# A change to a kernel

A Trainium2 kernel in raw Bass. Each change is traced through the code before it is run; then its result is given, and at the end why.

## The inputs

From the reference program:

~~~python
D_MODEL = 1024
BATCH = 1
SEQ = 512
DEPTH = 1
CHUNK = 64
Q_BLOCK = 128
ROPE_THETA = 500000.0
EPS = 1e-6
NEG = -1e30
MLA_HEADS = 8
MLA_Q_LORA = 384
MLA_KV_LORA = 256
MLA_NOPE = 64
MLA_ROPE = 32
MLA_V = 64
DSA_HEADS = 8
DSA_HEAD_DIM = 64
DSA_ROT = DSA_HEAD_DIM // 4
IDX_HEADS = 8
IDX_DIM = 64
IDX_ROT = IDX_DIM // 4
DSA_TOPK_MAX = 256
N_GROUPS = 8
EXPERTS_PER_GROUP = 4
N_EXPERTS = N_GROUPS * EXPERTS_PER_GROUP
EXPERT_FF = 256
TOPK_IN_GROUP = 2
IN_SIZES = (
    MLA_Q_LORA,
    MLA_KV_LORA,
    MLA_ROPE,
    DSA_HEADS * DSA_HEAD_DIM,
    DSA_HEADS * DSA_HEAD_DIM,
    DSA_HEADS * DSA_HEAD_DIM,
    IDX_HEADS * IDX_DIM,
    IDX_DIM,
    IDX_HEADS,
    D_MODEL,
    D_MODEL,
)
IN_WIDTH = sum(IN_SIZES)
DEPTH_2 = 2
HEAD_DIM = 128
ROT_DIM = HEAD_DIM // 4
DIL_PAIRS = ((128, 1), (512, 4), (2048, 16))
N_GROUPS_2 = len(DIL_PAIRS)
A_HEADS = D_MODEL // HEAD_DIM
A_WIDTH = A_HEADS * HEAD_DIM
A_QKV = N_GROUPS_2 * A_WIDTH
B_KEY = 128
B_VAL = 128
def setup_inputs(seed=0):
    out = dict(first_inputs(seed))
    for name, value in second_inputs(seed + 1).items():
        if name != "x":
            out[name + "_2"] = value
    return out
def setup_inputs(seed=0):
    import zlib
    import numpy as np
    out = dict(_drawn_inputs(seed))
    spreads = {}
    factors = {'mla_q_norm_g': 3.529,
     'mla_kv_norm_g': 2.89,
     'b_router_group': 4.009,
     'b_router_expert': 4.466,
     'q_gain_a_2': 8.0,
     'k_gain_a_2': 8.0,
     'mem_norm_gain_2': 8.0,
     'mem_q_gain_2': 8.0,
     'mem_k_gain_2': 8.0,
     'o_gain_b_2': 8.0}
    for name, (base, spread) in spreads.items():
        noise = np.random.default_rng([zlib.crc32(name.encode()), seed]).standard_normal(out[name].shape)
        drawn = base * np.exp(spread * noise) if base else spread * noise
        out[name] = __import__('jax').numpy.asarray(drawn.astype(out[name].dtype))
    for name, factor in factors.items():
        out[name] = (out[name] * factor).astype(out[name].dtype)
    return out
~~~

## The kernel

This version passes the check below. Parts that the changes do not touch are left out, as marked.

~~~python
from contextlib import ExitStack
import numpy as np
import concourse.bass as bass
from concourse import mybir
F32 = mybir.dt.float32
F32R = mybir.dt.float32r
I32 = mybir.dt.int32
ALU = mybir.AluOpType
ACT = mybir.ActivationFunctionType
AX = mybir.AxisListType
P = 128
T, D = 512, 1024
NT, KD = T // P, D // P
EPS = 1e-6
NEG = -1e30
LOW = -3e38
GONE = -3.4e38
THETA = 500000.0
RAW, SPL = 6, 4
PIECE = 1024
H8 = 8
TOPK = min(256, T // 4)
NGRP, EPG, FF = 8, 4, 256
# ... lines 24 to 75 left out
def build(nc, A, out):
    ctx = ExitStack()
    with ctx:
        def sb(name, shape, dt=F32):
            return ctx.enter_context(nc.sbuf_tensor(name, shape, dt))
        sems = {}
        def S(name):
            if name not in sems:
                sems[name] = ctx.enter_context(nc.semaphore(name))
            return sems[name]
# ... lines 86 to 98 left out
        pb = ctx.enter_context(nc.psum_tensor("pb", [P, 8, 512], F32))
        ACC = [pb[:, i, :] for i in range(4)]
        TP = [pb[:, 4 + i, :] for i in range(2)]
        SC = [pb[:, 6 + i, :] for i in range(2)]
# ... lines 103 to 141 left out
        chunks = []
        CH = {}
        def chunk(name, srcs, n, at, k, per, nt=NT, mem=False, order=None):
            first = len(pieces)
# ... lines 146 to 223 left out
        TPU, ntp = {}, [0]
# ... lines 225 to 248 left out
            tpu(f"fl{hh}", 4)
        for c in range(3):
            tpu(f"y1{c}", 4)
        AU, nau = {}, 0
# ... lines 253 to 258 stand in the diff
        piece_used = S("piece_used")
        acc_ready = S("acc_ready")
        acc_free = [S(f"acc_free{t}") for t in range(NT)]
        tp_ready = S("tp_ready")
# ... lines 263 to 269 stand in the diff
        top[0] = phase0 + 4096
        qk_tok = take(3072, NT, H8, 96)
        qaT = take(4096, H8, T)
        kaT = take(4096, H8, T)
        v_a = take(2048, NT, 512)
# ... lines 275 to 286 left out
        o_tokb = qkvb[:, :, 0:512]
        y_pos = a0 + 8480 + 4096 + 2048 + 512
        y1 = view(y_pos, 4096, NT, D)
        gb = [view(a0 + 12576, 2048, NT, 512),
              view(a0 + 8480, 2048, NT, 512)]
# ... lines 292 to 298 stand in the diff
        kidup = work2[:, 2048:2560].rearrange("p (t c) -> p t c", t=NT)
        ropetmp2 = work2[:, 0:3072]
        wi_s = stat(32).rearrange("p (t h) -> p t h", t=NT)
        max8 = stat(8)
        def norm_cols(n):
# ... lines 304 to 313 left out
        att_mx, att_nm, att_l, att_rl = stat(12), stat(4), stat(4), stat(4)
        w_slot = lambda buf, p, i: buf[:, i, 0:slot_cols(p)]
        def mla_unit(i):
            h, qt = i // NT, i % NT
            kw = P * (qt + 1)
            return dict(q=qaT[0:96, h, qt * P:qt * P + P], k=kaT[0:96, h, 0:kw], mask=cmask[:, 512 - kw:512], scale=96 ** -0.5,
# ... lines 320 to 326 stand in the diff
            return dict(q=qkbT[r0:r0 + 64, h // 2, qt * P:qt * P + P], k=qkbT[r0:r0 + 64, 4 + h // 2, 0:kw], mask=mask, scale=0.125,
                        kw=kw, v=[qkvb[:, b, 1024 + 64 * h:1088 + 64 * h] for b in range(qt + 1)],
                        dv=64, o=o_tokb[:, qt, 64 * h:64 * h + 64], sb=s_sb2, pt=pt2)
        top[0] = a0 + 4096
        c_moe = take(C_MOE - C_BASE)
        before, iota_g, iota_s, iota_p = (const(k, c_moe, C_BASE) for k in ("before", "iota_g", "iota_s", "iota_p"))
# ... lines 333 to 446 left out
        def mem_unit(i):
            h, qt = i // NT, i % NT
            return dict(q=qmT[:, h, qt * P:qt * P + P], k=kmT[:, h, :], mask=None, scale=HD ** -0.5, kw=MEM,
                        v=[vm[:, b, P * h:P * h + P] for b in range(2)], dv=P,
                        o=mix[:, qt, 1024 + P * h:1152 + P * h], sb=ms_sb, pt=mpt)
        def dil_unit(hd, r):
# ... lines 453 to 455 left out
            return dict(s=[(DS[0], q(0), kT[:, b, 0, :], wmask[:, (3 - r) * P:(7 - r) * P], sc(0)),
# ... lines 457 to 459 left out
                        o=mix[:, r, P * hd:P * hd + P], U=AU["dil"] + NT * hd + r)
        DS = [SC[0], SC[1][:, 0:P], SC[1][:, P:2 * P]]
        D_OUT = SC[1][:, 2 * P:3 * P]
        def attention_step(i):
            return ("scores", "probs", "output")[i % 3], i // 3
        AHEAD = 3
        LOOK = 3
# ... lines 467 to 472 stand in the diff
            return ACC[u % 4][:, 0:n]
        block = ctx.enter_context(nc.Block())
        @block.sync
        def _(sp):
# ... lines 477 to 512 left out
        def wait_acc(eng, j, t):
            c = chunks[j]
            if t == c["nt"] - 1:
                eng.wait_ge(piece_used, c["first"] + c["count"])
            else:
                eng.wait_ge(acc_ready, readies[j] + t + 1)
        def wait_tp_read(eng, name, n):
            for par in range(2):
                last = max(u for u in range(TPU[name], TPU[name] + n) if u % 2 == par) if n > 1 or TPU[name] % 2 == par else None
                if last is not None:
                    eng.wait_ge(tp_free[par], last // 2 + 1)
        def wait_used(eng, name):
            eng.wait_ge(piece_used, chunks[CH[name]]["first"] + chunks[CH[name]]["count"])
        def wait_read(eng, name, t):
            eng.wait_ge(acc_free[t], bank_uses[CH[name]][t] + 1)
# ... lines 528 to 535 left out
            def link(ins):
                chain[0] += 1
                ins.then_inc(S("pool_step"), 1)
                pool.wait_ge(S("pool_step"), chain[0])
# ... lines 540 to 662 left out
        def _(act):
            his = [0]
            def feed(p):
                if p >= NP:
                    return
                act.wait_ge(raw_in[p % RAW], 96 * (p // RAW + 1))
                if p >= SPL:
                    act.wait_ge(piece_used, p - SPL + 1)
                act.activation(w_slot(whi, p, p % SPL), w_slot(wraw, p, p % RAW), ACT.Copy).then_inc(hi_done, 1)
# ... lines 672 to 674 left out
            def after(j):
                feed(chunks[j]["first"] + chunks[j]["count"] - 1 + SPL)
            def evac(name, dst, func=ACT.Copy, scale=1.0):
                j = CH[name]
                during(j)
                for t in range(chunks[j]["nt"]):
                    wait_acc(act, j, t)
                    src = ACC[t][:, 0:chunks[j]["n"]]
                    d = dst(t)
                    if len(d.shape) == 3:
                        src = src.rearrange("p (h c) -> p h c", h=d.shape[1])
                    act.activation(d, src, func, scale=scale).then_inc(acc_free[t], 1)
                after(j)
            def hi(name, i, dst, src, gain=None):
                act.wait_ge(tp_ready, TPU[name] + i + 1)
                act.activation(dst, src, ACT.Copy, scale=1.0 if gain is None else gain).then_inc(act_hi, 1)
            def tcopy(name, i, dst, src, scale=1.0):
                u = TPU[name] + i
                act.wait_ge(tp_ready, u + 1)
                act.activation(dst, src, ACT.Copy, scale=scale).then_inc(tp_free[u % 2], 1)
            def tb(name, i):
                return TP[(TPU[name] + i) % 2]
            def sumsq(src, junk, ss, name, t):
                if t:
                    act.wait_ge(norm_ss, so_far(name, 1, t))
                act.activation(junk, src, ACT.Square, accum_out=ss).then_inc(norm_ss, 1)
# ... lines 701 to 703 left out
            def attention(name, unit, n):
                U0 = AU[name]
                def out_of_psum(i):
                    u = unit(i)
                    U = U0 + i
                    act.wait_ge(att_o, U + 1)
                    act.wait_ge(att_r, U + 1)
                    act.activation(u["o"], SC[U % 2][:, 0:u["dv"]], ACT.Copy, scale=att_rl[:, U % 4:U % 4 + 1]
                                   ).then_inc(att_done, 1)
                def exponentials(i):
                    u = unit(i)
                    U = U0 + i
                    act.wait_ge(att_m, U + 1)
                    s = u["sb"][U % len(u["sb"])][:, 0:u["kw"]]
                    masked = u["mask"] is not None
                    act.activation(s, s if masked else scores_out(U, u["kw"]), ACT.Exp, bias=att_nm[:, U % 4:U % 4 + 1],
                                   scale=1.0 if masked else u["scale"],
                                   accum_out=att_l[:, U % 4:U % 4 + 1]).then_inc(att_p, 1)
                for i in range(n + 2):
                    if i < n:
# ... lines 724 to 729 stand in the diff
                        act.wait_ge(head_red, so_far(name, 3, t))
                    wait_read(act, chunk, t)
                    act.activation(sq, tok[:, t, :], ACT.Square).then_inc(head_sq, 1)
                root(name, dst)
# ... lines 734 to 763 left out
            def gate_out(l, c, tmp):
                j = CH[f"gate{l}{THIRDS[l][c]}"]
                for t in range(NT):
                    n = NT * c + t
                    wait_acc(act, j, t)
                    if l == 1 and c < 2:
                        act.activation(ACC[t], ACC[t], ACT.Silu).then_inc(S("silu_in"), 1)
# ... lines 771 to 773 left out
                    act.activation(tmp[n % len(tmp)], ACC[t][:, :], ACT.Silu).then_inc(acc_free[t], 1)
# ... lines 775 to 796 left out
            for name, c0, w in (("cq", 0, 384), ("ckv", 384, 256)):
                for t in range(NT):
                    act.wait_ge(acc_free[t], 2)
# ... lines 800 to 814 left out
            attention("mla", mla_unit, 32)
# ... lines 816 to 818 left out
            for name, tok, c0 in (("idx0", idx, 0), ("idx1", idx, 292), ("qkvb0", qkvb, 0), ("qkvb1", qkvb, 512),
                                  ("qkvb2", qkvb, 1024)):
                evac(name, lambda t: tok[:, t, c0:c0 + chunks[CH[name]]["n"]])
# ... lines 822 to 824 left out
            for i in range(8):
                tcopy("qkb", i, qkbT[:, i, :], tb("qkb", i))
            for n in range(24):
                kw = P * (n // 8 + 2)
                act.wait_ge(S("idx_mm"), n + 1)
# ... lines 830 to 843 stand in the diff
            for i in range(2):
                during(CH[f"ob{i}"])
                after(CH[f"ob{i}"])
            wait_used(act, "gb1")
            for k in range(KD):
                hi("y", k, AT_hi[:, k, :], tb("y", k))
            for i in range(2):
                during(CH[f"out{i}"])
                after(CH[f"out{i}"])
# ... lines 853 to 858 left out
            for t in range(NT):
                act.wait_ge(norm_xs, so_far("ffn", 2, t + 1))
                act.activation(xs_hi[:, t, :], bigt[:, t, :], ACT.Copy).then_inc(S("xs_hi"), 1)
            act.wait_ge(S("rt_exp"), 1)
            act.activation(r_e, r_d, ACT.Exp).then_inc(S("rt_exp_done"), 1)
            memory_squares(0, gen_sil.rearrange("p a b -> p (a b)"))
            act.wait_ge(S("rt_exp"), 2)
            act.activation(r_e2, r_d2, ACT.Exp).then_inc(S("rt_exp_done"), 1)
            act.wait_ge(S("key_mm"), 1)
            act.activation(keyrow, ACC[2], ACT.Copy).then_inc(S("key_row"), 1)
            act.wait_ge(S("rt_comb"), 1)
            act.activation(comb_s[:, :, 0:4], comb4, ACT.Copy).then_inc(S("comb_hi"), 1)
            memory_root(0)
            def feed_in(g, j):
# ... lines 873 to 877 left out
                act.activation(whi[:, p % SPL, :], wraw[:, p % RAW, :], ACT.Copy).then_inc(hi_done, 1)
# ... lines 879 to 881 left out
            def gathered(g, i):
                act.wait_ge(tp_ready, g * 2 + (TPU["moe"] + i + 1))
                for k in range(4):
                    r = act.activation(xg_hi[:, 4 * i + k, :], TP[i][:, k * P:k * P + P], ACT.Copy,
                                       scale=g_ffn[:, 4 * i + k:4 * i + k + 1])
                r.then_inc(act_hi, 1)
            def silu(g, e):
                act.wait_ge(piece_used, g * PPG + (P_MOE + piece_of["gu", e, 3] + 1))
                act.wait_ge(S("hid_done"), g * EPG + (e + 1))
                act.activation(sg_sb[e % 2], ACC[e % 2][:, 0:FF], ACT.Silu).then_inc(S("silu"), 1)
            def hidden_hi(g, e):
                act.wait_ge(S("hd_t"), g * EPG + (e + 1))
                act.activation(hd_hi[e % 2], SC[e % 2][:, 0:FF], ACT.Copy).then_inc(S("hd_hi"), 1)
# ... lines 895 to 898 left out
            def group(g, last):
# ... lines 900 to 916 left out
                for n in range(2):
                    act.activation(y_hi[:, 512 * n:512 * n + 512], ACC[2 + n], ACT.Copy).then_inc(S("y_hi"), 1)
# ... lines 919 to 946 left out
            for hd in range(9):
                for i in range(12):
                    step, r = attention_step(i)
                    if hd:
                        u = dil_unit(hd - 1, r)
                        U = u["U"]
# ... lines 953 to 1068 left out
        def _(dve):
            chain, los = [0], [0]
            def link(ins):
                chain[0] += 1
                ins.then_inc(S("dve_step"), 1)
                dve.wait_ge(S("dve_step"), chain[0])
            def feed(p):
                if p >= NP or lo_by_pool(p):
                    return
                dve.wait_ge(hi_done, p + 1)
                dve.tensor_tensor(w_slot(wlo, p, p % SPL), w_slot(wraw, p, p % RAW), w_slot(whi, p, p % SPL).bitcast(F32),
                                  ALU.subtract).then_inc(lo_done[p % SPL], 1)
# ... lines 1081 to 1083 left out
            def after(j):
                feed(chunks[j]["first"] + chunks[j]["count"] - 1 + SPL)
            def flow(name):
                during(CH[name])
                after(CH[name])
            def lo(name, i, dst, src, hi, gain=None):
# ... lines 1090 to 1096 left out
                r.then_inc(tp_free[u % 2], 1)
# ... lines 1098 to 1122 left out
            def attention(name, unit, n):
                U0 = AU[name]
                def maxima(i):
                    u, U = unit(i), U0 + i
                    r, kw = U % 4, u["kw"]
                    nm, mx = att_nm[:, r:r + 1], att_mx[:, 3 * r:3 * r + 1]
                    dve.wait_ge(att_s, U + 1)
                    if u["mask"] is None:
                        link(dve.tensor_reduce(mx, scores_out(U, kw), AX.X, ALU.max))
                        dve.tensor_scalar(nm, mx, -u["scale"], None, ALU.mult).then_inc(att_m, 1)
                    else:
                        link(dve.tensor_tensor_reduce(u["sb"][U % len(u["sb"])][:, 0:kw], scores_out(U, kw), u["mask"], u["scale"],
                                                      LOW, ALU.add, ALU.max, mx))
                        dve.tensor_scalar(nm, mx, -1.0, None, ALU.mult).then_inc(att_m, 1)
                for i in range(LOOK):
                    maxima(i)
                for i in range(n):
                    u, U = unit(i), U0 + i
                    if i + LOOK < n:
                        maxima(i + LOOK)
                    pt = u["pt"][i % len(u["pt"])]
                    if i >= len(u["pt"]):
                        dve.wait_ge(att_o, U - len(u["pt"]) + 1)
                    tu = TPU[name] + i
                    dve.wait_ge(tp_ready, tu + 1)
# ... lines 1148 to 1153 stand in the diff
                for t in range(NT):
                    wait_acc(dve, j, t)
                    d = dst(t)
                    dve.tensor_tensor(d, ACC[t][:, :], d, ALU.add).then_inc(acc_free[t], 1)
                after(j)
# ... lines 1159 to 1163 left out
            def memory_stage(l, rows, scaled, place):
                name = f"n{l + 2}"
                row_norm(name, NT, D, rows, dst=scaled)
                flow(f"mkv{l}0")
# ... lines 1168 to 1170 left out
                head_norm(f"km{l}", km_tok, 2, mg[l][:, P:2 * P], msq)
                flow(f"qm{l}")
                head_norm(f"qm{l}", qm_tok, NT, mg[l][:, 0:P], msq)
                flow(f"mkv{l}1")
                attention(f"mat{l}", mem_unit, 16)
# ... lines 1176 to 1182 stand in the diff
                        dve.wait_ge(S("silu_in"), NT * c + t + 1)
                        dve.tensor_tensor(m, m, ACC[t], ALU.mult).then_inc(acc_free[t], 1)
                        continue
                    wait_read(dve, f"gate{l}{i}", t)
                    dve.tensor_tensor(m, m, tmp[(NT * c + t) % len(tmp)], ALU.mult).then_inc(S(f"gated{l}"), 1)
# ... lines 1188 to 1226 left out
            for name in ("idx0", "idx1", "qkvb0", "qkvb1", "qkvb2"):
                flow(name)
            dve.wait_ge(S("b_rot"), 2)
            dve.wait_ge(tp_ready, TPU["ki"] + 1)
            for n in range(24):
                qt, h = 1 + n // 8, n % 8
                kw = P * (qt + 1)
                sc, w = score[:, qt - 1, 0:kw], wi_s[:, qt, h:h + 1]
                dve.wait_ge(S("idx_relu"), n + 1)
                if h == 0:
                    dve.tensor_scalar(sc, rel[n % 2][:, 0:kw], w, None, ALU.mult).then_inc(S("idx_add"), 1)
                else:
                    dve.wait_ge(S("idx_add"), n)
                    dve.scalar_tensor_tensor(sc, rel[n % 2][:, 0:kw], w, sc, ALU.mult, ALU.add).then_inc(S("idx_add"), 1)
# ... lines 1241 to 1246 stand in the diff
                    qt, r = 1 + n // ROUNDS, n % ROUNDS
                    kw = P * (qt + 1)
                    sc, left = score[:, qt - 1, 0:kw], tk[:, 0:kw]
                    src = left if r else sc
                    link(dve.max(max8, src))
                    link(dve.match_replace(left, max8, src, GONE))
# ... lines 1253 to 1263 stand in the diff
                            wait_read(dve, "g" + name[1:], t)
# ... lines 1265 to 1275 stand in the diff
                j = CH[f"ob{i}"]
                during(j)
# ... lines 1278 to 1283 stand in the diff
                    y = y1[:, t, 512 * i:512 * i + 512]
                    wait_read(dve, f"ob{i}", t)
                    dve.tensor_tensor(y, y, gb[i][:, t, :], ALU.add).then_inc(S("y_sum"), 1)
                after(j)
            for k in range(KD):
# ... lines 1289 to 1297 left out
            link(dve.tensor_tensor(lg, ACC[0][:, 0:NT * 40].rearrange("p (t c) -> p t c", t=NT), rows(b_rt, 40), ALU.add))
# ... lines 1299 to 1366 left out
            def gathered(g, i):
# ... lines 1368 to 1371 left out
                r.then_inc(tp_free[i], 1)
# ... lines 1373 to 1483 left out
            for hd in range(9):
                for i in range(12):
                    step, r = attention_step(i)
                    if hd:
                        u = dil_unit(hd - 1, r)
                        U = u["U"]
# ... lines 1490 to 1578 left out
            for hh in range(2):
# ... lines 1580 to 1584 left out
                for i in range(4):
                    H = 4 * hh + i
# ... lines 1587 to 1618 left out
                def collect(m):
# ... lines 1620 to 1624 left out
                    if i == 0:
                        mask = lmask[:, 7, :].bitcast(I32).unsqueeze(1).broadcast_to([P, NT, P])
                        dve.copy_predicated(diag, mask, src).then_inc(S("gl_c"), 1)
                    elif i <= 7:
                        half = 1 << i - 1
                        mask = halves(lmask[:, i - 1, :], half)[1].bitcast(I32).unsqueeze(1).broadcast_to([P, NT, 64 // half, half])
# ... lines 1631 to 1639 left out
                first, end = 36 * hh, 36 * hh + 36
# ... lines 1641 to 1647 left out
                for n in range(first, end):
# ... lines 1649 to 1652 left out
                    H = n // 9
# ... lines 1654 to 1675 left out
        def _(pe):
            PASSES = lambda ah, al, bh, bl: ((ah, bh), (ah, bl), (al, bh))
            def project_piece(name, i):
                for t in range(chunks[CH[name]]["nt"]):
                    project_tile(name, i, t)
            def project_tile(name, i, t):
                j = CH[name]
                c = chunks[j]
                n, per, nt = c["n"], c["per"], c["nt"]
                p = c["first"] + i
                if t == 0:
                    pe.wait_ge(lo_done[p % SPL], p // SPL + 1)
                if i == 0 and bank_uses[j][t]:
                    pe.wait_ge(acc_free[t], bank_uses[j][t])
                for kk in range(per):
                    kc = i * per + kk
                    cols = slice(t * P, t * P + P)
                    ah, al = ((AT_mem_hi[:, kc, cols], AT_mem_lo[:, kc, cols]) if c["mem"] else
                              (AT_hi[:, (c["at"] + kc) % 12, cols], AT_lo[:, (c["at"] + kc) % 12, cols]))
                    bh, bl = (w[:, p % SPL, kk * n:kk * n + n] for w in (whi, wlo))
                    for q, (a, b) in enumerate(PASSES(ah, al, bh, bl)):
                        mm = pe.matmul(ACC[t][:, 0:n], a, b, start=kc == 0 and q == 0,
                                       stop=i == c["count"] - 1 and kk == per - 1 and q == 2)
                if t == nt - 1:
                    mm.then_inc(piece_used, 1)
                elif i == c["count"] - 1:
                    mm.then_inc(acc_ready, 1)
            def project(name, operand=None):
                c = chunks[CH[name]]
                if isinstance(operand, str):
                    operand = range(TPU[operand], TPU[operand] + c["count"] * c["per"])
                for i in range(c["count"]):
                    if operand is not None:
                        for u in operand[i * c["per"]:(i + 1) * c["per"]]:
                            pe.wait_ge(tp_free[u % 2], u // 2 + 1)
                    project_piece(name, i)
            def transposes(name, i, blocks):
                u = TPU[name] + i
                if u >= 2:
                    pe.wait_ge(tp_free[u % 2], u // 2)
                at = 0
                for b in blocks:
                    tr = pe.transpose(TP[u % 2][0:b.shape[1], at:at + P], b, ident)
                    at += P
                tr.then_inc(tp_ready, 1)
# ... lines 1721 to 1725 left out
            def attention(name, unit, n):
                U0 = AU[name]
                def scores(i):
                    u, U = unit(i), U0 + i
                    pe.matmul(scores_out(U, u["kw"]), u["q"], u["k"], start=True, stop=True).then_inc(att_s, 1)
                def probs_t(i):
                    u, U = unit(i), U0 + i
                    pe.wait_ge(att_p, U + 1)
                    s = u["sb"][U % len(u["sb"])]
                    transposes(name, i, [s[:, P * b:P * b + P] for b in range(u["kw"] // P)])
                def output(i):
                    u, U = unit(i), U0 + i
# ... lines 1738 to 1744 stand in the diff
                    mm.then_inc(att_o, 1)
                for i in range(LOOK):
                    scores(i)
                for i in range(n + 1):
# ... lines 1749 to 1754 stand in the diff
            def read_all(name):
                for t in range(chunks[CH[name]]["nt"]):
                    wait_read(pe, name, t)
            def memory_t(l):
                rows_t(f"mem{l}", KD, lambda t: memx[l][:, t, :], nt=2)
            def memory_stage(l, rows):
                project(f"mkv{l}0", f"mem{l}")
                rows_t(f"n{l + 2}", KD, rows)
                project(f"qm{l}", f"n{l + 2}")
                for name, tok, nt in ((f"km{l}", km_tok, 2), (f"qm{l}", qm_tok, NT)):
                    if tok is qm_tok:
                        project(f"mkv{l}1")
# ... lines 1767 to 1799 left out
            wait_tp_read(pe, "ka", H8)
# ... lines 1801 to 1804 left out
            pe.wait_ge(att_done, AU["mla"] + 32)
# ... lines 1806 to 1822 left out
            for n in range(24):
                qt, h = 1 + n // 8, n % 8
                r0 = 64 * (h % 2)
                kw = P * (qt + 1)
                if n >= 2:
# ... lines 1828 to 1840 stand in the diff
            project("ob1")
            pe.wait_ge(S("y_sum"), 2 * NT)
            for k in range(KD):
                transposes("y", k, [y1[:, t, P * k:P * k + P] for t in range(NT)])
            project("out0", "y")
            project("out1")
# ... lines 1847 to 1851 left out
            read_all("out1")
            for t in range(NT):
                for k in range(KD):
                    mm = pe.matmul(ACC[0][:, 40 * t:40 * t + 40], h2T[:, k, t * P:t * P + P], w_rt[:, k, :],
                                   start=k == 0, stop=k == KD - 1)
            mm.then_inc(S("rt_mm"), 1)
            pe.wait_ge(S("rt_oneh"), 1)
            for t in range(NT):
                for b in range(t + 1):
                    mm = pe.matmul(ACC[1][:, 8 * t:8 * t + 8], before if b == t else ones, oneh[:, b, :],
                                   start=b == 0, stop=b == t)
            mm.then_inc(S("rank_mm"), 1)
            pe.wait_ge(S("rt_over"), 1)
            pe.matmul(ACC[1][:, 64:64 + NT], ones, r_over, start=True, stop=True).then_inc(S("over_mm"), 1)
            pe.wait_ge(S("key_b"), 1)
            for t in range(NT):
                mm = pe.matmul(ACC[2][:, t * P:t * P + P], keyb[:, t, :], ident, start=True, stop=True)
            mm.then_inc(S("key_mm"), 1)
# ... lines 1870 to 1875 left out
            def gather(g, i):
                pe.wait_ge(tp_free[i], g + (TPU["moe"] // 2))
                for k in range(4):
                    n = 0
                    cols = slice((4 * i + k) * P, (4 * i + k) * P + P)
                    for part in (xs_hi, xs_lo):
                        for t in range(NT):
                            mm = pe.matmul(TP[i][:, k * P:k * P + P], part[:, t, cols], pick[:, t, :], start=n == 0, stop=n == 7)
                            n += 1
                mm.then_inc(tp_ready, 1)
            def slot_weights(g):
                for t in range(NT):
                    mm = pe.matmul(ACC[1][:, 0:2 * EPG], pick[:, t, :], comb_s[:, t, :], start=t == 0, stop=t == NT - 1)
                mm.then_inc(S("ws_mm"), 1)
            def gate_up(g, e, qs):
                for q in qs:
# ... lines 1892 to 1896 left out
                    if e == 0 and q % 2 == 0:
                        pe.wait_ge(tp_free[q // 2], g + (TPU["moe"] // 2 + 1))
                    for kk in range(2):
                        k = 2 * q + kk
                        bh, bl = (w[:, s, kk * 512:kk * 512 + 512] for w in (whi, wlo))
                        for n, (a, b) in enumerate(PASSES(xg_hi[:, k, :], xg_lo[:, k, :], bh, bl)):
                            mm = pe.matmul(ACC[e % 2], a, b, start=k == 0 and n == 0, stop=k == 7 and n == 2)
                    mm.then_inc(piece_used, 1)
# ... lines 1905 to 1911 left out
            def down(g, e):
                for b in range(2):
# ... lines 1914 to 1916 left out
                    for n in range(2):
# ... lines 1918 to 1920 left out
                        for q, (x, y) in enumerate(PASSES(hd_hi[e % 2][:, b * P:b * P + P], hd_lo[e % 2][:, b * P:b * P + P], bh, bl)):
                            mm = pe.matmul(ACC[2 + n], x, y, start=e == 0 and b == 0 and q == 0, stop=e == 3 and b == 1 and q == 2)
                    mm.then_inc(piece_used, 1)
            def scatter(g, tiles):
                for i in tiles:
# ... lines 1926 to 1931 left out
                    for q, y in enumerate((y_hi, y_lo)):
                        mm = pe.matmul(SC[i % 2], put[:, t * P:t * P + P], y[:, 512 * n:512 * n + 512], start=q == 0, stop=q == 1)
                    mm.then_inc(S("sc_ready"), 1)
# ... lines 1935 to 1971 left out
            with pe.If(pe.value_load(flag[0:1, 0:1], min_val=0, max_val=T) > 0):
                with pe.Fori(0, NGRP * EPG) as e:
                    pe.wait_ge(S("gen_in"), e * 48 + 48)
                    for f in range(2):
                        for w in range(2):
                            for k in range(KD):
                                mm = pe.matmul(ACC[2 * w + f], gen_gu[:, w, k, f * P:f * P + P], h2T[:, k, :],
                                               start=k == 0, stop=k == KD - 1)
                    mm.then_inc(S("gen_gu"), 1)
                    pe.wait_ge(S("gen_hid"), e + 2)
                    for i in range(2 * NT):
                        t, n = i // 2, i % 2
                        pe.wait_ge(S("gen_add"), e * 8 + (i + 1))
                        for f in range(2):
                            mm = pe.matmul(SC[i % 2], gen_hid[:, f, t * P:t * P + P], gen_d[:, f, 512 * n:512 * n + 512],
                                           start=f == 0, stop=f == 1)
                        mm.then_inc(S("gen_y"), 1)
# ... lines 1989 to 1992 left out
            for hd in range(9):
                for i in range(12):
                    step, r = attention_step(i)
                    if hd:
                        u = dil_unit(hd - 1, r)
                        U, name = u["U"], f"da{r}_{hd - 1}"
                        if step == "scores":
                            if r == 0:
# ... lines 2001 to 2007 stand in the diff
                        elif step == "probs":
                            pe.wait_ge(att_p, U + 1)
                            transposes(name, 0, [d_s[:, P * b:P * b + P] for b in range(4)])
                            transposes(name, 1, [d_s[:, P * b:P * b + P] for b in (4, 5)])
                        else:
                            wait_tp_read(pe, name, 2)
                            for b, v in enumerate(u["v"]):
                                mm = pe.matmul(D_OUT, d_pt[:, P * b:P * b + P], v, start=b == 0, stop=b == 5)
                            mm.then_inc(att_o, 1)
                    if hd == 8:
                        project_piece(f"gate0{THIRDS[0][i // 4]}", i % 4)
# ... lines 2019 to 2021 left out
                    project_piece(f"{'qkv'[i // 4]}d{hd}", i % 4)
# ... lines 2023 to 2036 left out
            for hh in range(2):
# ... lines 2038 to 2053 left out
                for h in range(4):
                    H = 4 * hh + h
                    for i in range(10):
# ... lines 2057 to 2075 left out
                        for c0, s, rhs in blocks:
# ... lines 2077 to 2079 left out
                            mm = pe.matmul(dst, tile(k, s), rhs, start=True, stop=True)
                        mm.then_inc(S("gl_mm"), 1)
# ... lines 2082 to 2086 left out
                    for t in range(NT):
                        for s in range(t + 1):
                            mm = pe.matmul(TP[H % 2][:, t * P:t * P + P], lA[:, s, t * P:t * P + P], lv[:, s, P * h:P * h + P],
                                           start=s == 0, stop=s == t)
                    mm.then_inc(S("gl_o"), 1)
# ... lines 2092 to 2124 left out
~~~

## The check

Each version is built for the chip and then run in the instruction-level simulator with its race detector on. The run must end, and the outputs must be finite and agree with the reference within bounds. A version can fail by a data race, a semaphore race, a deadlock, NaN or inf, wrong values, a read of memory that it has not written, or a refusal by the build. The simulator fills memory that was never written with NaN and refuses most reads of bytes that still belong to an earlier tile.

## Change 1, to the kernel above

~~~diff
--- before.py
+++ after.py
@@ -253,6 +253,8 @@
         for name, n in (("mla", 32), ("dsa", 32), ("mat0", 16), ("dil", 32), ("mat1", 16)):
             AU[name] = nau
             nau += n
+        def outs(U):
+            return U - 32 if U >= AU["dsa"] + 32 else U
         raw_in = [S(f"raw_in{i}") for i in range(RAW)]
         hi_done = S("hi_done")
         lo_done = [S(f"lo_done{i}") for i in range(SPL)]
@@ -263,7 +265,7 @@
         tp_free = [S(f"tp_free{i}") for i in range(2)]
         act_hi = S("act_hi")
         att_s, att_m, att_p = S("att_s"), S("att_m"), S("att_p")
-        att_r, att_o, att_done = S("att_r"), S("att_o"), S("att_done")
+        att_r, att_o, att_done, att_c = S("att_r"), S("att_o"), S("att_done"), S("att_c")
         phase = S("phase")
         xr = take(4096, NT, D)
         cqkv = view(phase0, 2688, NT, 672)
@@ -292,7 +294,7 @@
         x1 = view(a0, 4096, NT, D)
         work2 = view(y_pos + 4096, 3072)
         assert y_pos + 4096 + 3072 <= n_arena
-        s_sb2 = [work2[:, 512 * i:512 * i + 512] for i in range(4)]
+        s_sb2 = [work2[:, 512 * i:512 * i + 512] for i in range(2)]
         pt2 = [work2[:, 2048:2560], work2[:, 2560:3072]]
         rel = [work2[:, 0:512], work2[:, 512:1024]]
         tk = work2[:, 1024:1536]
@@ -320,7 +322,7 @@
                         kw=kw, v=[v_a[:, b, 64 * h:64 * h + 64] for b in range(qt + 1)],
                         dv=64, o=o_tok[:, qt, 64 * h:64 * h + 64], sb=att_s_sb, pt=att_pt)
         def dsa_unit(i):
-            h, qt = i // NT, i % NT
+            h, qt = i % H8, i // H8
             kw = P * (qt + 1)
             r0 = 64 * (h % 2)
             mask = cmask[:, 384:512] if qt == 0 else score[:, qt - 1, 0:kw]
@@ -467,6 +469,10 @@
         def gate_steps(hh):
             pairs = [(f"gate1{i}", q, t) for i in GATES[hh] for q in range(4) for t in range(NT)]
             return [(2 + 2 * s if hh == 0 else 1 + s + 4 * (s // 16),) + step for s, step in enumerate(pairs)]
+        def tiles_of(*names):
+            return [(nm, q, t) for nm in names for q in range(chunks[CH[nm]]["count"]) for t in range(NT)]
+        BESIDE_INDEX = tiles_of("ga0", "ga1")[:24]
+        BESIDE_DSA = tiles_of("gb0", "gb1")
         def halving(m):
             return 9 * (m // 10) + max(m % 10, 1) - 1
         def scores_out(u, n):
@@ -724,6 +730,30 @@
                         exponentials(i)
                     if i >= 2:
                         out_of_psum(i - 2)
+            def attention_beside(name, unit, n, tiles):
+                U0 = AU[name]
+                def out_of_psum(i):
+                    u, U, tu = unit(i), U0 + i, TPU[name] + i
+                    act.wait_ge(att_o, U + 1)
+                    act.wait_ge(att_r, U + 1)
+                    act.activation(u["o"], TP[tu % 2][:, 0:u["dv"]], ACT.Copy, scale=att_rl[:, U % 4:U % 4 + 1]
+                                   ).then_inc(tp_free[tu % 2], 1)
+                for i in range(n + 1):
+                    if i < n:
+                        u, U = unit(i), U0 + i
+                        act.wait_ge(att_m, U + 1)
+                        s = u["sb"][U % len(u["sb"])][:, 0:u["kw"]]
+                        act.activation(s, s, ACT.Exp, bias=att_nm[:, U % 4:U % 4 + 1],
+                                       accum_out=att_l[:, U % 4:U % 4 + 1]).then_inc(att_p, 1)
+                    if i == 16:
+                        for t in range(NT):
+                            wait_acc(act, CH["gb0"], t)
+                            act.activation(gb[0][:, t, :], ACC[t], ACT.Copy).then_inc(acc_free[t], 1)
+                    if i:
+                        out_of_psum(i - 1)
+                        nm, q, t = tiles[i - 1]
+                        if t == NT - 1:
+                            feed(chunks[CH[nm]]["first"] + q + SPL)
             def head_norm(name, chunk, tok, nt, dst, sq):
                 for t in range(nt):
                     if t:
@@ -830,14 +860,28 @@
                 if n >= 2:
                     act.wait_ge(S("idx_add"), n - 1)
                 act.activation(rel[n % 2][:, 0:kw], SC[n % 2][:, 0:kw], ACT.Relu, scale=0.125).then_inc(S("idx_relu"), 1)
-            for i in range(2):
-                evac(f"ga{i}", lambda t: y1[:, t, 512 * i:512 * i + 512], ACT.Sigmoid)
+                if n:
+                    nm, q, t = BESIDE_INDEX[n - 1]
+                    if nm == "ga0" and q == 3:
+                        wait_acc(act, CH["ga0"], t)
+                        act.activation(y1[:, t, 0:512], ACC[t], ACT.Sigmoid).then_inc(acc_free[t], 1)
+                    if t == NT - 1:
+                        feed(chunks[CH[nm]]["first"] + q + SPL)
+            j = CH["ga1"]
+            feed(chunks[j]["first"] + 1 + SPL)
+            feed(chunks[j]["first"] + 2 + SPL)
+            for t in range(NT):
+                wait_acc(act, j, t)
+                act.activation(y1[:, t, 512:1024], ACC[t], ACT.Sigmoid).then_inc(acc_free[t], 1)
+            after(j)
             for i in range(2):
                 during(CH[f"oa{i}"])
                 after(CH[f"oa{i}"])
-            evac("gb0", lambda t: gb[0][:, t, :], ACT.Sigmoid)
-            attention("dsa", dsa_unit, 32)
-            evac("gb1", lambda t: gb[1][:, t, :], ACT.Sigmoid)
+            attention_beside("dsa", dsa_unit, 32, BESIDE_DSA)
+            for t in range(NT):
+                wait_acc(act, CH["gb1"], t)
+                act.activation(gb[1][:, t, :], ACC[t], ACT.Sigmoid).then_inc(acc_free[t], 1)
+            act.activation(gb[0], gb[0], ACT.Sigmoid).then_inc(S("gb0_sig"), 1)
             wait_used(act, "oa1")
             for k in range(4):
                 hi("ob", k, AT_hi[:, 8 + k, :], tb("ob", k))
@@ -1148,6 +1192,32 @@
                     dve.tensor_copy(pt[:, 0:u["kw"]], TP[tu % 2][:, 0:u["kw"]]).then_inc(tp_free[tu % 2], 1)
                     dve.wait_ge(att_p, U + 1)
                     dve.reciprocal(att_rl[:, U % 4:U % 4 + 1], att_l[:, U % 4:U % 4 + 1]).then_inc(att_r, 1)
+            def attention_beside(name, unit, n, tiles, between):
+                U0 = AU[name]
+                def maxima(i):
+                    u, U = unit(i), U0 + i
+                    r, kw = U % 4, u["kw"]
+                    nm, mx = att_nm[:, r:r + 1], att_mx[:, 3 * r:3 * r + 1]
+                    dve.wait_ge(att_s, U + 1)
+                    link(dve.tensor_tensor_reduce(u["sb"][U % len(u["sb"])][:, 0:kw], SC[U % 2][:, 0:kw], u["mask"], u["scale"],
+                                                  LOW, ALU.add, ALU.max, mx))
+                    dve.tensor_scalar(nm, mx, -1.0, None, ALU.mult).then_inc(att_m, 1)
+                maxima(0)
+                for i in range(n):
+                    u, U, tu = unit(i), U0 + i, TPU[name] + i
+                    if i + 1 < n:
+                        maxima(i + 1)
+                    pt = u["pt"][i % len(u["pt"])]
+                    if i >= len(u["pt"]):
+                        dve.wait_ge(att_o, U - len(u["pt"]) + 1)
+                    dve.wait_ge(tp_ready, tu + 1)
+                    dve.tensor_copy(pt[:, 0:u["kw"]], TP[tu % 2][:, 0:u["kw"]]).then_inc(att_c, 1)
+                    dve.wait_ge(att_p, U + 1)
+                    dve.reciprocal(att_rl[:, U % 4:U % 4 + 1], att_l[:, U % 4:U % 4 + 1]).then_inc(att_r, 1)
+                    nm, q, t = tiles[i]
+                    if t == NT - 1:
+                        feed(chunks[CH[nm]]["first"] + q + SPL)
+                    between(i)
             def accumulate(name, dst, fed=0):
                 j = CH[name]
                 during(j, fed)
@@ -1176,7 +1246,7 @@
             def gate(l, c, tmp):
                 i = THIRDS[l][c]
                 if l == 0 and i == 1:
-                    dve.wait_ge(att_done, AU["dil"] + 32)
+                    dve.wait_ge(att_done, outs(AU["dil"] + 32))
                 for t in range(NT):
                     m = mix[:, t, 512 * i:512 * i + 512]
                     if l == 1 and c < 2:
@@ -1241,6 +1311,10 @@
                 if h == 7:
                     dve.wait_ge(S("idx_add"), n + 1)
                     link(dve.tensor_tensor(sc[:, kw - P:kw], sc[:, kw - P:kw], cmask[:, 384:512], ALU.add))
+                if n:
+                    nm, q, t = BESIDE_INDEX[n - 1]
+                    if t == NT - 1:
+                        feed(chunks[CH[nm]]["first"] + q + SPL)
             ROUNDS = TOPK // 8
             def top_rounds(first, count):
                 for n in range(first, first + count):
@@ -1253,11 +1327,11 @@
                     if r == ROUNDS - 1:
                         link(dve.tensor_tensor(sc, left, sc, ALU.is_equal))
                         link(dve.tensor_scalar(sc, sc, NEG, None, ALU.mult))
-            done = 0
-            some = -(-(NT - 1) * ROUNDS // sum(chunks[CH[name]]["count"] for name in ("ga0", "ga1", "oa0", "oa1", "gb0")))
-            for name in ("ga0", "ga1", "oa0", "oa1", "gb0"):
+            done, early = 0, 2 * ROUNDS
+            some = early // 7
+            for name in ("ga1", "oa0", "oa1"):
                 j = CH[name]
-                for q in range(chunks[j]["count"]):
+                for q in range(1 if name == "ga1" else 0, chunks[j]["count"]):
                     if name[0] == "o" and q == chunks[j]["count"] - 1:
                         for t in range(NT):
                             wait_acc(dve, j, t)
@@ -1265,11 +1339,12 @@
                             y = y1[:, t, 512 * int(name[2]):512 * int(name[2]) + 512]
                             dve.tensor_tensor(y, ACC[t][:, :], y, ALU.mult).then_inc(acc_free[t], 1)
                     feed(chunks[j]["first"] + q + SPL)
-                    more = min(some, (NT - 1) * ROUNDS - done)
+                    more = min(some, early - done)
                     top_rounds(done, more)
                     done += more
-            attention("dsa", dsa_unit, 32)
-            flow("gb1")
+            top_rounds(done, early - done)
+            attention_beside("dsa", dsa_unit, 32, BESIDE_DSA,
+                             lambda i: top_rounds(early + i - 2, 1) if 2 <= i < 2 + ROUNDS else None)
             for k in range(4):
                 lo("ob", k, AT_lo[:, 8 + k, :], tb("ob", k), AT_hi[:, 8 + k, :])
             for i in range(2):
@@ -1278,6 +1353,8 @@
                 for t in range(NT):
                     wait_acc(dve, j, t)
                     wait_read(dve, f"gb{i}", t)
+                    if i == 0:
+                        dve.wait_ge(S("gb0_sig"), 1)
                     b = gb[i][:, t, :]
                     dve.tensor_tensor(b, ACC[t][:, :], b, ALU.mult).then_inc(acc_free[t], 1)
                 for t in range(NT):
@@ -1738,7 +1815,7 @@
                     tu = TPU[name] + i
                     pe.wait_ge(tp_free[tu % 2], tu // 2 + 1)
                     if U >= 2:
-                        pe.wait_ge(att_done, U - 1)
+                        pe.wait_ge(att_done, outs(U - 1))
                     pt, nb = u["pt"][i % len(u["pt"])], u["kw"] // P
                     for b in range(nb):
                         mm = pe.matmul(SC[U % 2][:, 0:u["dv"]], pt[:, P * b:P * b + P], u["v"][b], start=b == 0, stop=b == nb - 1)
@@ -1749,6 +1826,34 @@
                     if i + LOOK < n:
                         scores(i + LOOK)
                     if i < n:
+                        probs_t(i)
+                    if i:
+                        output(i - 1)
+            def attention_beside(name, unit, n, tiles):
+                U0 = AU[name]
+                def scores(i):
+                    u, U = unit(i), U0 + i
+                    if i >= 2:
+                        pe.wait_ge(att_m, U - 1)
+                    pe.matmul(SC[U % 2][:, 0:u["kw"]], u["q"], u["k"], start=True, stop=True).then_inc(att_s, 1)
+                def probs_t(i):
+                    u, U = unit(i), U0 + i
+                    pe.wait_ge(att_p, U + 1)
+                    s = u["sb"][U % len(u["sb"])]
+                    transposes(name, i, [s[:, P * b:P * b + P] for b in range(u["kw"] // P)])
+                def output(i):
+                    u, U, tu = unit(i), U0 + i, TPU[name] + i
+                    pe.wait_ge(att_c, i + 1)
+                    pt, nb = u["pt"][i % len(u["pt"])], u["kw"] // P
+                    for b in range(nb):
+                        mm = pe.matmul(TP[tu % 2][:, 0:u["dv"]], pt[:, P * b:P * b + P], u["v"][b], start=b == 0, stop=b == nb - 1)
+                    mm.then_inc(att_o, 1)
+                scores(0)
+                for i in range(n + 1):
+                    if i + 1 < n:
+                        scores(i + 1)
+                    if i < n:
+                        project_tile(*tiles[i])
                         probs_t(i)
                     if i:
                         output(i - 1)
@@ -1828,13 +1933,14 @@
                     pe.wait_ge(S("idx_relu"), n - 1)
                 pe.matmul(SC[n % 2][:, 0:kw], qiT[r0:r0 + 64, h // 2, qt * P:qt * P + P], kiT[r0:r0 + 64, 0:kw],
                           start=True, stop=True).then_inc(S("idx_mm"), 1)
-            for name in ("ga0", "ga1", "oa0", "oa1", "gb0"):
+                project_tile(*BESIDE_INDEX[n])
+            for i in (2, 3):
+                project_piece("ga1", i)
+            for name in ("oa0", "oa1"):
                 project(name)
             pe.wait_ge(S("idx_relu"), 24)
-            read_all("gb0")
-            attention("dsa", dsa_unit, 32)
-            project("gb1")
-            pe.wait_ge(att_done, AU["dsa"] + 32)
+            attention_beside("dsa", dsa_unit, 32, BESIDE_DSA)
+            wait_tp_read(pe, "dsa", 32)
             for k in range(4):
                 transposes("ob", k, [o_tokb[:, t, P * k:P * k + P] for t in range(NT)])
             project("ob0", "ob")
@@ -2001,7 +2107,7 @@
                                 wait_tp_read(pe, f"dk_{hd - 1}", 3)
                                 read_all(f"vd{hd - 1}")
                             if U > AU["dil"]:
-                                pe.wait_ge(att_done, U)
+                                pe.wait_ge(att_done, outs(U))
                             for dst, q, k, _, _ in u["s"]:
                                 mm = pe.matmul(dst[:, 0:k.shape[1]], q, k, start=True, stop=True)
                             mm.then_inc(att_s, 1)
~~~

### Trace

1. Hunks in order.
- `outs(U)` is added. It maps a unit number to an `att_done` count.
- Semaphore `att_c` is added.
- `s_sb2` shrinks from four slots to two, `work2[:, 0:1024]`.
- `dsa_unit` becomes `h, qt = i % H8, i // H8`.
- `tiles_of`, `BESIDE_INDEX` (24 tiles) and `BESIDE_DSA` are added.
- ACT gains `attention_beside` (TP banks, `tp_free`, `gb0` copied at i == 16). `ga0`/`ga1` are evacuated beside the indexer, and the `gb0` sigmoid moves to the end with `gb0_sig`.
- DVE gains its `attention_beside` (`att_c`, top-k rounds in between). The gate wait becomes `outs(AU["dil"] + 32)`, feeds move, and the early rounds become 32.
- DVE waits for `gb0_sig` before multiplying.
- PE `output` in the old `attention` waits `outs(U - 1)`. PE gains `attention_beside`, projection tiles beside the indexer, `wait_tp_read(pe, "dsa", 32)`, and `outs(U)` in the dilated scores.

2. Shapes. PIECE = 1024 at n = 512 gives 2 k-blocks per piece, so KD = 8 gives 4 pieces. The gate uses (`q == 3`, `piece first + 2`) agree. `BESIDE_DSA` has 2 × 4 × 4 = 32 tiles, one per unit. `BESIDE_INDEX` is all 16 tiles of `ga0` and q = 0, 1 of `ga1`; PE then projects pieces 2 and 3. Every tile is issued once.

3. Can two `s_sb2` slots be overwritten too early? DVE `maxima(i + 1)` at trip i writes slot (U+1)%2, last read by the transposes of unit i-1. Trip i-1 waited `dve.wait_ge(tp_ready, tu + 1)` for exactly that unit. At trip 0, `maxima(1)` writes slot 1, which was `rel[1]`, read by DVE itself in the indexer before the later linked rounds. `tk` is `work2[:, 1024:1536]` and `pt2` starts at 2048, so neither overlaps a slot.

4. Score banks. `scores(i)` waits `att_m` >= U-1 for i >= 2, so unit U-2's maximum has read SC[U%2]. Units 0 and 1 follow `idx_relu` 24. Exp now reads SBUF only. For unit 2 (U = 34) the wait is 33, which counts units 0..32. Ordered.

5. TP banks now carry both transposes and outputs. Unit i: transposes into TP[tu%2], DVE copies and increments `att_c`, PE waits `att_c` >= i+1 and writes the output there. ACT waits `att_o` and `att_r`, reads, and increments `tp_free[tu % 2]` once. The next user, unit i+2, waits `tp_free` >= u//2. One increment per unit is kept, so later TPU counts hold. Meanwhile the other unit lives in the other bank, so no PSUM bank is shared between engines without order.

6. `pt2`: DVE waits `att_o` >= U-1 from i = 2, so output i-2 has finished reading. `att_rl[U%4]` is rewritten at U+4 after `tp_ready` of U+4, which implies ACT's read of U+2. Closed.

7. Top-k timing. TOPK = 128, ROUNDS = 16. Rounds 0..31 (qt 1 and 2) finish before DSA; `between(i)` for i = 2..17 runs rounds 32..47, qt = 3. The first unit with qt 3 is i = 24, whose maximum is taken at i = 23. The masks are complete, and the final scaling is linked.

8. Does the interleaving hang inside DSA? DVE trip 3 calls `feed` for the piece four ahead, which waits `hi_done` unless `lo_by_pool` gives the piece to Pool; ACT issues it at loop 4 after exp(4) and `out_of_psum(3)`. Exp(4) needs `maxima(4)`, done at trip 3. `att_o` for unit 3 needs `att_c` 4 and `att_p`, both given, and tile 4 uses a piece fed earlier. At i = 16 ACT drains `gb0` after tiles 0..15, which PE has issued at trip 15; PE tile 16 then gets `acc_free[0]`. At the end, tile 31 is issued before `probs_t(31)`, and ACT loop 32 does `out_of_psum(31)`. Pool's share of feeding is in left-out lines and is not judged.

9. Could the in-place sigmoid of `gb[0]` read copies still in flight? The copies increment `acc_free[t]`; PE waits for these before the first `gb1` tiles; ACT waits for all `gb1` banks before the sigmoid. Ordered through PE. DVE waits `gb0_sig`. Early writes to `y1` depend on left-out layout lines; no fault is shown.

10. `o_tokb` is read after `wait_tp_read(pe, "dsa", 32)`. Both parities' last increments come from ACT's last output writes, so dropping the `att_done` wait here loses nothing.

11. Now the `att_done` counts. AU: mla 0, dsa 32, mat0 64, dil 80, mat1 112. Only the old ACT `attention` increments `att_done`; DSA no longer does. After mla it is 32, and after DSA still 32. The function is `return U - 32 if U >= AU["dsa"] + 32 else U`, with threshold 64.

12. First trips of `mat0` on PE: `if U >= 2: pe.wait_ge(att_done, outs(U - 1))`. At i = 0, U = 64, so the argument is 63. Since 63 < 64, `outs(63)` returns 63. The wait is for 63 with the semaphore at 32. For comparison, i = 1 gives `outs(64)` = 32, and mla's last unit gives `outs(30)` = 30; only the boundary unit is wrong.

13. Can anything else raise it from 32 to 63? ACT's `out_of_psum(0)` for mat0 waits `att_o` >= 65, which PE increments only after the blocked wait. Mat0 could add only 16 anyway, reaching 48. The dilated units come later on both queues and need PE. PE's mat0 call itself sits in left-out lines of `memory_stage`, but DVE calls `attention(f"mat{l}", mem_unit, 16)` and AU reserves mat0. PE has no other printed producer of its `att_o`. The queue stops.

14. The dilated waits are sound: `outs(81)` = 49, which is 32 + 16 + 1. They are never reached.

15. Forecast: the DSA interleaving closes on the printed lines. PE stands for ever at the first output of `mat0`, waiting for 63 on a count of 32, on every schedule. The uncertain `y1` layout ranks below this. A deadlock is expected.

Verdict before the run: it deadlocks (chance of passing: 3 in 100).

### Result

The version deadlocked.

~~~text
DeadlockException: Deadlock detected!
simulate(): machine quiescent with 19 timeline(s) still parked — deadlock:
  Core 0: ACT waits for PE, PE waits for ACT.
  The program has branches, so an instruction said to be still to come may never run.
  Core 0: ACT is stuck at I-2981 (EventSemaphore, just before kernel.py:717): att_o (Sem125) is 64 and must be >= 65. PE I-12782 (Matmult, kernel.py:1821) would add 1, but comes 1 instruction after I-12781, where PE is stuck; 63 more instructions would add to it.
  Core 0: PE is stuck at I-12781 (Matmult, kernel.py:1821): att_done (Sem126) is 32 and must be >= 63. ACT I-2982 (Activation, kernel.py:717) would add 1, but comes 1 instruction after I-2981, where ACT is stuck; 63 more instructions would add to it.
  Core 0: DVE is stuck at I-6465 (TensorReduce, kernel.py:1175): att_s (Sem121) is 69 and must be >= 70. PE I-12783 (Matmult, kernel.py:1807) would add 1, but comes 2 instructions after I-12781, where PE is stuck; 58 more instructions would add to it.
  Core 0: SP is stuck at I-410 (DMACopy, kernel.p
~~~

## Trying a fix

Steps 11 to 13 found it: PE's stuck I-12781 waits for `att_done` 63, which is `outs(63)`, on 32, and ACT's `att_o` wait for 65 hangs behind it. Counts between 32 and 64 must map to 32; `outs` is the shared place. The message is cut at SP.

~~~diff
--- before.py
+++ after.py
@@ -255,5 +255,5 @@
             nau += n
         def outs(U):
-            return U - 32 if U >= AU["dsa"] + 32 else U
+            return U - 32 if U >= AU["dsa"] + 32 else min(U, AU["dsa"])
         raw_in = [S(f"raw_in{i}") for i in range(RAW)]
         hi_done = S("hi_done")
~~~

`outs(63)` becomes 32, which mla has already supplied, and `outs(64)` stays 32, so the map is continuous. SC[0] is safe for the first `mat0` output: `wait_tp_read(pe, "dsa", 32)` follows ACT's waits on `att_r`, hence DVE's last score reads. Counts up to 32 and from 64 are unchanged. The remaining risk is a left-out `att_done` wait that still uses the old absolute count, or a later fault hidden by this stop; neither is shown. Chance of passing: 86 in 100.

The patched version passed the check.

The run passed, so it confirms the new value of `outs(63)` and shows no later fault; the patched version was not run on a chip. The patch cures the fault: it asks for the 32 mla outputs, which PE has already awaited, and gives up no overlap of the change. Clamping the argument in PE's `output` would also do, but `outs` serves the gate and the dilated scores too. The try's reason that SC[0] is safe covers only the DSA score reads. The printed `scatter` also writes `SC[i % 2]`, and both the place of mat0's call and the reads of those banks are in left-out lines; for them only the passing run speaks.

## Why change 1 failed

The rule comes from the code: a wait's target must be a count that its semaphore can reach before the waiting instruction. Before the change, each DSA output raised `att_done`, so the unit number was itself a reachable count when mat0 began. A chip would hang too (not run): the Trainium skill's page "Debugging Trainium Hangs" lists unsatisfiable semaphore waits as a cause.

The trace in hindsight. The forecast was right, and by the right cause: step 12 and the counts in step 13 decide it, and they hold. Step 11 is false in "Only the old ACT `attention` increments `att_done`". After mla that function adds 16 for mat0 and 16 for mat1, which is 32, while the message counts 1 + 63 = 64 increments still to come; the other 32 match the number of dilated units. This does not alter the finding, since they come later. Step 1 is false where it says that `ga1` is evacuated beside the indexer: in the ACT hunk only `ga0` is read out inside the 24-trip loop, and the sigmoid of `ga1` follows the loop, after PE's pieces 2 and 3. This does not bear on the deadlock either. Step 13 is too wide where it says that PE has no other printed producer of `att_o`: the dilated block prints `mm.then_inc(att_o, 1)` too. Those increments come later on PE's own queue, so they cannot free it. Step 13 placed PE's mat0 call in left-out lines; the message confirms the wait. Steps 8 and 9 left Pool's feeding and the early `y1` writes open; the patched version keeps both unchanged and passed, so the simulator finds no fault there.

To carry over. When one stage stops incrementing a semaphore whose waits are computed from global unit numbers, evaluate the new translation for the first units after that stage, including arguments such as U - 1 that still fall inside the removed range.
